# A change to a kernel

A Trainium2 kernel in Tile. Each change is traced through the code before it is run; then its result is given, and at the end why.

## The inputs

From the reference program:

~~~python
D_MODEL = 1024
BATCH = 1
SEQ = 512
DEPTH = 2
RG_WIDTH = D_MODEL // 2
RG_BLOCKS = 8
RG_BLOCK = RG_WIDTH // RG_BLOCKS
CONV_WIDTH = 4
RG_C = 8.0
GLA_HEADS = 4
GLA_VDIM = D_MODEL // 2
GLA_KDIM = GLA_VDIM // 2
GLA_HK = GLA_KDIM // GLA_HEADS
GLA_HV = GLA_VDIM // GLA_HEADS
GLA_LOWRANK = 16
GLA_GATE_TAU = 16.0
GLA_CHUNK = 64
EVEN_IN = 2 * RG_WIDTH + 2 * GLA_KDIM + 2 * GLA_VDIM + GLA_LOWRANK
MIX_WIDTH = RG_WIDTH + GLA_VDIM
FOX_HEADS = 16
FOX_HD = D_MODEL // FOX_HEADS
FOX_BLOCK = 128
ODD_IN = 4 * D_MODEL + FOX_HEADS
D_FF = 4 * D_MODEL
N_EVEN = (DEPTH + 1) // 2
N_ODD = DEPTH // 2
ALPHA = (2 * DEPTH) ** 0.25
BETA = (8 * DEPTH) ** -0.25
LN_EPS = 1e-5
RMS_EPS = 1e-6
kernel_name = "hybrid_rglru_gla_fox_deepnorm_adaln"
~~~

The reference program's inputs, by name, type and shape:

~~~text
x: float32 [1, 512, 1024]
c: float32 [1, 1024]
ada_w: float32 [2, 2, 1024, 3072]
ada_b: float32 [2, 2, 3072]
ln_g: float32 [2, 2, 1024]
ln_b: float32 [2, 2, 1024]
ev_w_in: float32 [1, 1024, 2576]
ev_conv_w: float32 [1, 4, 512]
ev_conv_b: float32 [1, 512]
ev_rg_wa: float32 [1, 8, 64, 64]
ev_rg_ba: float32 [1, 512]
ev_rg_wx: float32 [1, 8, 64, 64]
ev_rg_bx: float32 [1, 512]
ev_rg_lam: float32 [1, 512]
ev_gla_w_up: float32 [1, 16, 256]
ev_gla_b_up: float32 [1, 256]
ev_gla_norm_g: float32 [1, 512]
ev_w_out: float32 [1, 1024, 1024]
od_w_in: float32 [1, 1024, 4112]
od_b_f: float32 [1, 16]
od_q_norm_g: float32 [1, 64]
od_k_norm_g: float32 [1, 64]
od_w_out: float32 [1, 1024, 1024]
mlp_w1: float32 [2, 1024, 4096]
mlp_b1: float32 [2, 4096]
mlp_w2: float32 [2, 4096, 1024]
mlp_b2: float32 [2, 1024]
~~~

## The kernel

This version passes the check below. Parts that the changes do not touch are left out, as marked.

~~~python
import math
from contextlib import ExitStack
import concourse.bass as bass
import concourse.tile as tile
from concourse import mybir
from concourse.masks import make_identity
F32 = mybir.dt.float32
F32R = mybir.dt.float32r
BF16 = mybir.dt.bfloat16
I32 = mybir.dt.int32
AF = mybir.ActivationFunctionType
ALU = mybir.AluOpType
AX = mybir.AxisListType
PSUM = bass.MemoryType.PSUM
DRAM = bass.MemoryType.DRAM
P = 128
D = 1024
S = 512
NT = S // P
KC = D // P
DFF = 4096
ALPHA = (2 * 2) ** 0.25
LN_EPS = 1e-5
RMS_EPS = 1e-6
RSQRT_MAGIC = float(0x5F3759DF)
GK = 0.7978845608028654
GC = 0.044715
NEG = -3.0e38
W_BUFS = 4
WS_BUFS = 2
S2_BUFS = 42
PRED = mybir.dt.uint32
WINOGRAD = (1,)
WINO_B = ("B11", "T3", "T1", "T2", "B21", "T4", "B22")
WINO_A = ("A11", "S3", "S1", "S2", "A12", "A22", "S4")
WINO_SRC = {"B11": (0, 0), "T3": (0, 1), "B21": (1, 0), "B22": (1, 1)}
class InOrder:
    def __init__(self, tc, engine, dma=False):
        self._tc, self._engine, self._last, self._dma, self.on = tc, engine, None, dma, False
    def __getattr__(self, name):
        f = getattr(self._engine, name)
        def call(*a, **k):
            x = f(*a, **k)
            if (name == "dma_start") == self._dma:
                if self.on and self._last is not None:
                    self._tc.add_manual_dep(x.ins, self._last.ins.name, mybir.DependencyInfo(
                        mybir.DependencyClass.NoSync, mybir.DependencyReason.DATA), reason="program order")
                self._last = x
            return x
        return call
class Engines:
    def __init__(self, tc):
        nc = tc.nc
        self.sync = InOrder(tc, nc.sync, True)
        self.tensor, self.vector, self.scalar, self.gpsimd = [
            InOrder(tc, e) for e in (nc.tensor, nc.vector, nc.scalar, nc.gpsimd)]
    def order(self, which):
        for c, e in zip("tvsgy", (self.tensor, self.vector, self.scalar, self.gpsimd, self.sync)):
            e.on = c in which
class Trunk:
    def __init__(self, ctx, tc, ins, out):
# ... lines 62 to 64 left out
        pool = lambda name, bufs, **k: ctx.enter_context(tc.tile_pool(name=name, bufs=bufs, **k))
        self.const = pool("const", 1)
        self.tiny = pool("tiny", 4)
        self.wp = pool("wp", W_BUFS)
# ... lines 69 to 75 left out
    def ps(self, name="ps"):
        return self.psum.tile([P, 512], F32, tag="ps", name=name)
    def s2(self, name, dtype=F32):
        return self.sp.tile([P, S], dtype, tag="s2", name=name)
    def u8(self, name, dtype=F32R, shape=(4, S)):
        return self.up.tile([P, *shape], dtype, tag="u8", name=name)
    def setup(self):
        nc, i, c = self.nc, self.i, self.const
        self.ident = c.tile([P, P], F32, name="ident")
        make_identity(self.tc.nc, self.ident)
        self.ones = c.tile([P, P], F32, name="ones")
        nc.vector.memset(self.ones, 1.0)
        self.ones_r = c.tile([P, P], F32R, name="ones_r")
        nc.vector.tensor_copy(self.ones_r, self.ones)
        self.eps = c.tile([P, 1], F32, name="eps")
        nc.gpsimd.memset(self.eps, LN_EPS)
        crow = c.tile([KC, P], F32, name="crow")
# ... lines 93 to 97 left out
        craw = c.tile([P, KC], F32, name="craw")
        nc.vector.tensor_copy(craw, pc[:, :KC])
        th = c.tile([P, KC], F32, name="cth")
        nc.scalar.activation(th, craw, AF.Tanh, scale=0.5)
        nc.vector.tensor_scalar(th, th, 0.5, 0.5, op0=ALU.mult, op1=ALU.add)
        self.cs = c.tile([P, KC], F32, name="cs")
        nc.vector.tensor_tensor(self.cs, th, craw, op=ALU.mult)
        self.cs2 = c.tile([P, KC, 2], F32, name="cs2")
# ... lines 106 to 108 left out
        for n in range(4):
            self.shift[n] = c.tile([P, KC], F32, name=f"shift{n}")
            self.scale1[n] = c.tile([P, KC], F32, name=f"scale{n}")
        self.mod_d = {n: self.dram.tile([1, 2 * D], F32, name=f"modd{n}") for n in range(1, 4)}
        self.gate_d = {2: self.dram.tile([1, D], F32, name="gated2")}
    def ada_bias(self):
        nc, i, c = self.nc, self.i, self.const
        raw = self.braw
        pt = self.ps()
        nc.tensor.transpose(pt[:, :96], raw[:96], self.ident[:96, :96])
        self.colB = c.tile([P, 96], F32, name="colB")
        nc.vector.tensor_copy(self.colB, pt[:, :96])
        self.colB1 = c.tile([P, KC], F32, name="colB1")
        nc.vector.tensor_scalar(self.colB1, self.colB[:, 8:16], 1.0, None, op0=ALU.add)
    def param_loads(self):
        nc, i = self.nc, self.i
        v = lambda a, s: a.rearrange(s, p=P)
        self.rawR, self.rawA = self.s2("rawR")[:, :P], self.s2("rawA")[:, :P]
        nc.gpsimd.memset(self.rawR, 0.0)
        r, L = 0, []
        load = lambda dst, src: L.append(lambda: nc.sync.dma_start(dst, src))
        for k, src in (
            (16, v(i["ev_conv_w"], "e j (c p) -> (e j c) p")),
            (4, v(i["ev_conv_b"], "e (c p) -> (e c) p")),
            (4, v(i["ev_rg_ba"], "e (c p) -> (e c) p")),
            (4, v(i["ev_rg_bx"], "e (c p) -> (e c) p")),
            (4, v(i["ev_rg_lam"], "e (c p) -> (e c) p")),
            (2, v(i["ev_gla_b_up"], "e (c p) -> (e c) p")),
            (4, v(i["ev_gla_norm_g"], "e (c p) -> (e c) p")),
        ):
            load(self.rawR[r:r + k, :], src)
            r += k
        for h in range(2):
            load(self.rawR[38:39, h * 64:h * 64 + 64], i["od_q_norm_g"])
            load(self.rawR[39:40, h * 64:h * 64 + 64], i["od_k_norm_g"])
        load(self.rawR[40:41, :16], i["od_b_f"])
        load(self.rawA[0:32, :], v(i["ln_g"], "l s (c p) -> (l s c) p"))
        load(self.rawA[32:64, :], v(i["ln_b"], "l s (c p) -> (l s c) p"))
        load(self.rawA[64:128, :], v(i["mlp_b1"], "l (c p) -> (l c) p"))
        return L
    def params(self):
# ... lines 150 to 153 left out
        self.colR = c.tile([P, 41], F32, name="colR")
        nc.vector.tensor_copy(self.colR, pt[:, :41])
        self.colA = c.tile([P, P], F32, name="colA")
        nc.vector.tensor_copy(self.colA, pt[:, P:2 * P])
        self.qg8 = c.tile([P, 1], F32, name="qg8")
        nc.vector.tensor_scalar(self.qg8, self.colR[:, 38:39], 0.125, None, op0=ALU.mult)
        self.hng = c.tile([P, 4], F32, name="hng")
        nc.vector.tensor_scalar(self.hng, self.colR[:, 34:38], 0.5, None, op0=ALU.mult)
        self.hba = c.tile([P, 4], F32, name="hba")
        nc.vector.tensor_scalar(self.hba, self.colR[:, 24:28], 0.5, None, op0=ALU.mult)
    def rg_decay(self):
        nc, c = self.nc, self.const
        lam = self.colR[:, 28:32]
        ab, e, s, s2, acc = [c.tile([P, 4], F32, name=f"lam{k}") for k in range(5)]
# ... lines 168 to 181 left out
        self.c8 = c.tile([P, 8], F32, name="c8")
# ... lines 183 to 187 left out
        tiles, rows = {}, {}
        def load(p):
            if p < len(pieces):
                n, cb, r2 = pieces[p]
                w = self.i["ada_w"][n // 2, n % 2]
                tiles[p] = []
                for q in range(2):
                    st = self.s2(f"ast{n}_{cb}_{r2}_{q}")
                    r = 2 * r2 + q
                    nc.sync.dma_start(st, w[r * P:r * P + P, cb * 512:cb * 512 + 512])
                    tiles[p].append(st)
        def halves(acc):
            hi, lo = self.s2("acch", F32R), self.s2("accl", F32R)
            nc.scalar.copy(hi, acc)
            nc.vector.tensor_tensor(lo, acc, hi.bitcast(F32), op=ALU.subtract)
            return hi, lo
# ... lines 204 to 259 left out
    def tick(self, k=1):
        for _ in range(k):
            for a in self.ada:
                next(a, None)
    def step(self, k=1):
        for _ in range(k):
            if self.later:
                self.later.pop(0)()
    def bc(self, src, name):
        t = []
        for h in range(2):
            x = self.s2(f"{name}_{h}")
            self.nc.sync.dma_start(x, src[:, h * 512:h * 512 + 512].broadcast_to([P, 512]))
            t.append(x)
        return t
    def plan_weights(self):
        i = self.i
        L = []
# ... lines 278 to 281 left out
        def alternate(n0):
            for q in range(n0, len(L)):
                if (q - n0) // 2 % 2:
                    self.wsmall.add(q)
        def out(w, n):
            for h in range(2):
                for b in range(2):
                    L.append(("half", w, h, b, n))
# ... lines 290 to 322 left out
    def w_dma(self):
# ... lines 324 to 335 left out
        st = self.wp.tile([P, *shape], F32, tag="ws", bufs=WS_BUFS, name="ws")
# ... lines 337 to 339 left out
    def split(self, src, cols, small, eng=None):
# ... lines 341 to 344 left out
        for q in range(n):
# ... lines 346 to 351 left out
            else:
                hi, lo = [self.wp.tile([P, *shape], F32R, tag=x, name=x) for x in ("wh", "wl")]
# ... lines 354 to 390 left out
    def wino_dma(self, w, r0, which):
# ... lines 392 to 394 left out
        if which in WINO_SRC:
            r, c = WINO_SRC[which]
            st = self.wp.tile([P, 4, 512], F32, tag="ws", bufs=WS_BUFS, name="ws")
            nc.sync.dma_start(st, block(r0 + 512 * r, 512 * c))
        if which == "T3":
            E = [self.s2(f"wE{k}") for k in range(4)]
# ... lines 401 to 405 left out
    def wino_b(self, which, st):
# ... lines 407 to 409 left out
        def halves(src, a):
            hi, lo = [self.wp.tile([P, 2, 512], F32R, tag=x, name=x) for x in ("wh", "wl")]
            if isinstance(src, list):
                for j in range(2):
                    nc.scalar.copy(hi[:, j], src[a + j])
                    sub(lo[:, j], src[a + j], hi[:, j].bitcast(F32))
            else:
                nc.scalar.copy(hi, src[:, a:a + 2, :])
                sub(lo, src[:, a:a + 2, :], hi.bitcast(F32))
            return [(hi[:, j], lo[:, j]) for j in range(2)]
# ... lines 420 to 439 left out
    def w_take(self):
        while self.n_split <= self.n_take:
            self.w_pre()
        r = self.wready.pop(self.n_take)
        self.n_take += 1
        return r
    def mm3(self, ps, terms, first=True, last=True):
        nc = self.nc
        n = len(terms)
        for k, (lh, ll, rh, rl) in enumerate(terms):
            nc.tensor.matmul(ps, lh, rh, start=(first and k == 0), stop=False)
            nc.tensor.matmul(ps, lh, rl, start=False, stop=False)
            nc.tensor.matmul(ps, ll, rh, start=False, stop=(last and k == n - 1))
    def uk(self, k, t0=0, t1=S):
        return (self.uh[k // 4][:, k % 4, t0:t1], self.ul[k // 4][:, k % 4, t0:t1])
    def proj_ch(self, ps, w, t0=0, t1=S):
        self.mm3(ps, [w[k] + self.uk(k, t0, t1) for k in range(KC)])
    def proj_late(self, ps, w, t0, t1):
        nc = self.nc
        for k in range(KC):
            u = self.uk(k, t0, t1)[0]
            nc.tensor.matmul(ps, w[k][0], u, start=(k == 0), stop=False)
            nc.tensor.matmul(ps, w[k][1], u, start=False, stop=False)
        for k in range(KC):
            nc.tensor.matmul(ps, w[k][0], self.uk(k, t0, t1)[1], start=False, stop=(k == KC - 1))
    def proj_tok(self, ps, w, t):
        self.mm3(ps, [self.uk(k, t * P, t * P + P) + w[k] for k in range(KC)])
    def new_u(self):
        self.uh = [self.u8(f"uh{k}") for k in range(2)]
        self.ul = [self.u8(f"ul{k}") for k in range(2)]
    def rsqrt(self, v, n):
        nc = self.nc
        sh = self.tiny.tile([P, n], I32, tag=f"rs_s{n}", name="rs_s")
        nc.vector.tensor_scalar(sh, v.bitcast(I32), 1, None, op0=ALU.logical_shift_right)
        yi = self.tiny.tile([P, n], I32, tag=f"rs_i{n}", name="rs_i")
        nc.vector.tensor_scalar(yi, sh, -1.0, RSQRT_MAGIC - 2.0 ** 31, op0=ALU.mult, op1=ALU.add)
        hv = self.tiny.tile([P, n], F32, tag=f"rs_h{n}", name="rs_h")
        nc.vector.tensor_scalar(hv, v, 0.5, None, op0=ALU.mult)
        y = self.tiny.tile([P, n], F32, tag=f"rs_y{n}", name="rs_y")
        t = self.tiny.tile([P, n], F32, tag=f"rs_t{n}", name="rs_t")
# ... lines 480 to 486 left out
    def stats(self, z):
        nc = self.nc
        st = self.tiny.tile([P, 2, 6], F32, tag="st", name="st")
        for h in range(2):
            nc.vector.bn_stats(st[:, h], z[h])
        mv = self.tiny.tile([P, 2], F32, tag="mv", name="mv")
        nc.vector.bn_aggr(mv, st)
        sd = self.tiny.tile([P, 2], F32, tag="sd2", name="sd")
        nc.scalar.activation(sd[:, 0:1], mv[:, 1:2], AF.Sqrt, bias=self.eps)
        nc.vector.reciprocal(sd[:, 1:2], sd[:, 0:1])
        return mv[:, 0:1], sd[:, 1:2]
    def normalize(self, z):
        nc = self.nc
        mu, r = self.stats(z)
        nc.vector.tensor_scalar(z[0], z[0], mu, r, op0=ALU.subtract, op1=ALU.mult)
        nc.vector.tensor_scalar(z[1], z[1], mu, r, op0=ALU.subtract, op1=ALU.mult)
    def to_u(self, z, t, G, B):
        nc = self.nc
        tok = slice(t * P, t * P + P)
        for h in range(2):
            pt = self.ps("pt")
            for k in range(4):
                nc.tensor.transpose(pt[:, k * P:k * P + P], z[h][:, k * P:k * P + P], self.ident)
            uf = self.s2("u32")
            u = uf.rearrange("p (k t) -> p k t", k=4)
            for k in range(4):
                kc = 4 * h + k
                if h == 0:
                    nc.scalar.activation(u[:, k], pt[:, k * P:k * P + P], AF.Identity,
                                         scale=G[:, kc:kc + 1], bias=B[:, kc:kc + 1])
                else:
                    nc.vector.tensor_scalar(u[:, k], pt[:, k * P:k * P + P], G[:, kc:kc + 1], B[:, kc:kc + 1],
                                            op0=ALU.mult, op1=ALU.add)
            nc.scalar.copy(self.uh[h][:, :, tok], u)
            nc.gpsimd.tensor_tensor(self.ul[h][:, :, tok], u, self.uh[h][:, :, tok].bitcast(F32), op=ALU.subtract)
    def mod_load(self, n):
        self.mod_rows = self.s2(f"modr{n}")[:16, :P]
        self.nc.sync.dma_start(self.mod_rows, self.mod_d[n].rearrange("o (r p) -> (o r) p", p=P))
    def fold(self, n):
        nc = self.nc
        pt = self.ps("pmod")
        nc.tensor.transpose(pt[:, :16], self.mod_rows, self.ident[:16, :16])
        nc.vector.tensor_tensor(self.shift[n], pt[:, 0:8], self.colB[:, n * 24:n * 24 + 8], op=ALU.add)
        nc.vector.tensor_tensor(self.scale1[n], pt[:, 8:16], self.colB[:, n * 24 + 8:n * 24 + 16], op=ALU.add)
        nc.vector.tensor_scalar(self.scale1[n], self.scale1[n], 1.0, None, op0=ALU.add)
        G = self.tiny.tile([P, KC], F32, tag="G", bufs=2, name="G")
        B = self.tiny.tile([P, KC], F32, tag="B", bufs=2, name="B")
        g = self.colA[:, (n - 1) * 8:n * 8]
        b = self.colA[:, 32 + (n - 1) * 8:32 + n * 8]
        nc.vector.tensor_tensor(G, g, self.scale1[n], op=ALU.mult)
        nc.vector.tensor_tensor(B, b, self.scale1[n], op=ALU.mult)
        nc.vector.tensor_tensor(B, B, self.shift[n], op=ALU.add)
        return G, B
    def residual_rows(self, n):
        nc, i = self.nc, self.i
        l, s = (n - 1) // 2, (n - 1) % 2
        A = self.bc(i["ln_g"][l, s:s + 1, :], f"rA{n}")
        B = self.bc(i["ln_b"][l, s:s + 1, :], f"rB{n}")
        for h in range(2):
            nc.gpsimd.tensor_scalar(A[h], A[h], ALPHA, 1.0, op0=ALU.mult, op1=ALU.mult)
            nc.gpsimd.tensor_scalar(B[h], B[h], ALPHA, 1.0, op0=ALU.mult, op1=ALU.mult)
        return A, B
    def residuals(self, n, X):
        nc = self.nc
        rows = []
        def some(t, h):
            if not rows:
                rows.extend(self.residual_rows(n))
            nc.gpsimd.tensor_tensor(X[t][h], X[t][h], rows[0][h], op=ALU.mult)
            nc.gpsimd.tensor_tensor(X[t][h], X[t][h], rows[1][h], op=ALU.add)
        self.later += [lambda t=t, h=h: some(t, h) for t in range(NT) for h in range(2)]
    def load_x(self, src):
        X = [[self.s2(f"X{t}_{h}") for h in range(2)] for t in range(NT)]
        for h in range(2):
            for t in range(NT):
                self.nc.sync.dma_start(X[t][h], src[t * P:t * P + P, h * 512:h * 512 + 512])
        return X
    def start(self):
        nc, i = self.nc, self.i
        win = i["ev_w_in"][0]
        ada = i["ada_w"][0, 0]
        self.setup()
        self.new_u()
        acc_ps = [self.ps(f"pst{m}") for m in range(5)]
        pz = self.ps("pz")
        AST, XS, WST, mods, hl, pts, pcs = {}, {}, {}, {}, {}, {}, {}
        GROUPS = [(0,), (1,), (2, 3), (4, 5), (6,), (7,)]
        of = {kc: n for n, g in enumerate(GROUPS) for kc in g}
        def load(n):
            g = GROUPS[n]
            k0, w = g[0] * P, len(g) * P
            nr = KC // len(g)
            AST[n] = []
            for r0 in range(0, KC, nr):
                t = self.u8(f"ast{k0}_{r0}", F32, (2, nr, w))
                for z in range(2):
                    nc.sync.dma_start(t[:, z], ada[r0 * P:(r0 + nr) * P, z * D + k0:z * D + k0 + w]
                                      .rearrange("(r p) f -> p r f", p=P))
                AST[n] += [t[:, :, r] for r in range(nr)]
        def load_x(n):
            g = GROUPS[n]
            k0, w = g[0] * P, len(g) * P
            XS[n] = []
            nt = NT // len(g)
            for b in range(len(g)):
                xs = self.s2(f"x{k0}").rearrange("p (t f) -> p t f", t=nt)
                nc.sync.dma_start(xs, i["x"][0, b * nt * P:(b + 1) * nt * P, k0:k0 + w]
                                  .rearrange("(t p) f -> p t f", p=P))
                XS[n].append(xs)
        def load_w(kc):
            wst = self.wp.tile([P, 2, 640], F32, tag="ws", bufs=WS_BUFS, name="ws")
            nc.sync.dma_start(wst, win[kc * P:kc * P + 256, 0:640].rearrange("(k p) f -> p k f", p=P))
            WST[kc] = WST[kc + 1] = wst
        def sums(n):
            w, zs = len(GROUPS[n]) * P, slice(0 if n else 1, 2)
            ma = [self.s2(f"mod{n}")[:, 0:2 * w].rearrange("p (z f) -> p z f", z=2) for _ in range(2)]
            for r in range(KC):
                m, src, c = ma[r % 2][:, zs], AST[n][r][:, zs], self.cs[:, r:r + 1]
                if r < 2:
                    nc.vector.tensor_scalar(m, src, c, None, op0=ALU.mult)
                else:
                    nc.vector.scalar_tensor_tensor(m, src, c, m, op0=ALU.mult, op1=ALU.add)
            nc.vector.tensor_tensor(ma[0][:, zs], ma[0][:, zs], ma[1][:, zs], op=ALU.add)
            mods[n] = ma[0]
        def columns(n):
            pc, m = self.ps("pc"), mods.pop(n)
            for q, kc in enumerate(GROUPS[n]):
                for z in range(2):
                    c0 = 4 * q + 2 * z
                    if n or z:
                        nc.tensor.matmul(pc[:, c0:c0 + 2], m[:, z, q * P:q * P + P], self.ones[:, 0:2],
                                         start=True, stop=True)
                    else:
                        for r in range(KC):
                            nc.tensor.matmul(pc[:, c0:c0 + 2], AST[n][r][:, z], self.cs2[:, r],
                                             start=(r == 0), stop=(r == KC - 1))
                pcs[kc] = pc, 4 * q
        def transposed(kc):
            n = of[kc]
            nt, f = NT // len(GROUPS[n]), (kc - GROUPS[n][0]) * P
            pts[kc] = self.ps("pt")
            for t in range(NT):
                nc.tensor.transpose(pts[kc][:, t * P:t * P + P], XS[n][t // nt][:, t % nt, f:f + P], self.ident)
        def modulate(kc):
            pc, c0 = pcs.pop(kc)
            sc, sh = self.scale1[0][:, kc:kc + 1], self.shift[0][:, kc:kc + 1]
            nc.scalar.activation(sh, pc[:, c0:c0 + 1], AF.Identity, bias=self.colB[:, kc:kc + 1])
            nc.scalar.activation(sc, pc[:, c0 + 2:c0 + 3], AF.Identity, bias=self.colB1[:, kc:kc + 1])
            u = self.s2("u32")
            nc.scalar.activation(u, pts.pop(kc), AF.Identity, scale=sc, bias=sh)
            uh, ul = self.uk(kc)
            nc.scalar.copy(uh, u)
            nc.gpsimd.tensor_tensor(ul, u, uh.bitcast(F32), op=ALU.subtract)
            if kc + 1 < KC:
                split(kc + 1)
        def split(kc):
            wst = WST[kc]
            hi = self.wp.tile([P, 640], F32R, tag="wh", name="wh")
            nc.scalar.copy(hi, wst[:, kc % 2])
            lo = self.wp.tile([P, 640], F32R, tag="wl", name="wl")
            nc.gpsimd.tensor_tensor(lo, wst[:, kc % 2], hi.bitcast(F32), op=ALU.subtract)
            hl[kc] = (hi, lo)
        def gemm(kc, part):
            hi, lo = hl.pop(kc) if part else hl[kc]
            uh, ul = self.uk(kc)
            a, z = kc == 0, kc == KC - 1
            ms = [slice(m * P, m * P + P) for m in range(5)]
            if part == 0:
                for m in range(5):
                    nc.tensor.matmul(acc_ps[m], hi[:, ms[m]], uh, start=a, stop=False)
            else:
                for m in range(5):
                    nc.tensor.matmul(acc_ps[m], lo[:, ms[m]], uh, start=False, stop=False)
                nc.tensor.matmul(pz[:32], wzs[:, kc, :], uh, start=a, stop=False)
                for m in range(5):
                    nc.tensor.matmul(acc_ps[m], hi[:, ms[m]], ul, start=False, stop=z)
                nc.tensor.matmul(pz[:32], wzs[:, kc, :], ul, start=False, stop=z)
        load(0)
        load_x(0)
        load_w(0)
        self.ada_bias()
        wz = self.const.tile([P, KC, 16], F32, name="wz")
        nc.sync.dma_start(wz, win[:, 2560:2576].rearrange("(k p) f -> p k f", p=P))
        load(1)
        load_x(1)
        nc.order("tsvy")
        load(2)
        load_x(2)
        load_w(2)
        sums(0)
        transposed(0)
        columns(0)
        split(0)
        modulate(0)
        wzs = self.const.tile([P, KC, 32], F32R, name="wzs")
        nc.vector.tensor_copy(wzs[:, :, 0:16], wz)
        nc.vector.tensor_tensor(wzs[:, :, 16:32], wz, wzs[:, :, 0:16].bitcast(F32), op=ALU.subtract)
        sums(1)
        load(3)
        load_x(3)
        load_w(4)
        sums(2)
        for f in self.param_loads():
            f()
        load(4)
        load(5)
        load_x(4)
        load_x(5)
        sums(3)
        for kc in range(KC):
            n = of[min(kc + 1, KC - 1)]
            new = kc + 1 < KC and GROUPS[n][0] == kc + 1
            if kc == 2:
                load_w(6)
                sums(4)
            if kc == 4:
                sums(5)
                self.w_dma()
            gemm(kc, 0)
            if kc + 1 < KC:
                transposed(kc + 1)
                if new:
                    columns(n)
                modulate(kc + 1)
            gemm(kc, 1)
        nc.order("tsv")
        self.w_pre()
        nc.order("")
        self.params()
        self.rg_decay()
        return acc_ps, pz
    def even(self):
        nc, tc, i, s2 = self.nc, self.tc, self.i, self.s2
        acc_ps, pz = self.start()
        self.ada = [self.ada_steps([(1, 0), (0, 4), (1, 1)], "g", False),
                    self.ada_steps([(1, 2), (0, 5), (1, 3)], "v", False)]
        wraw, wuh, wup = s2("wraw")[:96, 0:256], s2("wuh", F32R)[:96, 0:256], s2("wup", F32R)[:96, 0:256]
        for h in range(6):
            nc.sync.dma_start(wraw[16 * h:16 * h + 16, :], i["ev_gla_w_up"][0])
        nc.gpsimd.tensor_copy(wuh, wraw)
        nc.gpsimd.tensor_copy(wup, wraw)
        nc.gpsimd.tensor_tensor(wup[32:64], wraw[32:64], wuh[32:64].bitcast(F32), op=ALU.subtract)
        EA, EB, VV, SS = [self.u8(x, F32) for x in ("EA", "EB", "VV", "SS")]
        WG = [EB[:, 2 + m].rearrange("p (q f) -> p q f", q=4) for m in range(2)]
        for m, nm in enumerate(("ev_rg_wa", "ev_rg_wx")):
            src = i[nm][0].rearrange("(q two) a b -> two a q b", two=2)
            nc.gpsimd.memset(WG[m], 0.0)
            for h in range(2):
                nc.sync.dma_start(WG[m][h * 64:h * 64 + 64, :, h * 64:h * 64 + 64], src[h])
        rmask = s2("rmask")
        nc.gpsimd.memset(rmask, 1.0)
        nc.gpsimd.memset(rmask.rearrange("p (n t) -> p n t", t=64)[:, :, 0:1], 0.0)
        cm = self.const.tile([P, P], PRED, name="cm")
        cf = s2("cf")[:, 0:P]
        nc.gpsimd.memset(cf, 1.0)
        nc.gpsimd.affine_select(out=cf, in_=cf, pattern=[[1, P]], compare_op=ALU.is_ge,
                                fill=0.0, base=0, channel_multiplier=-1)
        nc.gpsimd.memset(cf[0:64, 64:128], 0.0)
        cmb = cm.rearrange("p (o t) -> p o t", o=1).broadcast_to([P, 2, P])
        zs = s2("zs", F32R)
        nc.scalar.copy(zs[0:32], pz[:32])
        nc.vector.tensor_tensor(zs[64:96], pz[:32], zs[0:32].bitcast(F32), op=ALU.subtract)
        nc.scalar.copy(zs[32:64], pz[:32])
        E1, E2, E3, dec = [], [], [], []
        def decays():
            py = self.ps("py"), self.ps("py")
            y, ay = [s2("y"), s2("y")], [s2("ay"), s2("ay")]
            for m in range(2):
                nc.tensor.matmul(py[m], wup[:, m * P:m * P + P], zs[:96], start=True, stop=True)
            nc.order("s")
            for m in range(2):
                nc.scalar.activation(y[m], py[m], AF.Identity, bias=self.colR[:, 32 + m:33 + m])
                nc.scalar.activation(ay[m], py[m], AF.Abs, bias=self.colR[:, 32 + m:33 + m])
            for m in range(2):
                nc.scalar.activation(ay[m], ay[m], AF.Exp, scale=-1.0)
            for m in range(2):
                nc.scalar.activation(ay[m], ay[m], AF.Ln, bias=1.0)
            nc.order("")
            for m in range(2):
                sf = s2("s")
                s = sf.rearrange("p (n t) -> p n t", t=64)
                nc.vector.scalar_tensor_tensor(y[m], y[m], 0.0, ay[m], op0=ALU.min, op1=ALU.subtract)
                nc.vector.tensor_tensor_scan(sf, rmask, y[m], 0.0, op0=ALU.mult, op1=ALU.add)
                e1, e2, e3f = EA[:, m], EA[:, 2 + m], EB[:, m]
                e3 = e3f.rearrange("p (n t) -> p n t", t=64)
                nc.gpsimd.tensor_tensor(e3, s[:, :, 63:64].broadcast_to([P, 8, 64]), s, op=ALU.subtract)
                nc.scalar.activation(e1, sf, AF.Exp, scale=1.0 / 16.0)
                nc.scalar.activation(e2, sf, AF.Exp, scale=-1.0 / 16.0)
                dd = self.const.tile([P, 8], F32, name=f"dec{m}")
                nc.scalar.activation(dd, s[:, :, 63], AF.Exp, scale=1.0 / 16.0)
                nc.scalar.activation(e3f, e3f, AF.Exp, scale=1.0 / 16.0)
                E1.append(e1)
                E2.append(e2)
                E3.append(e3f)
                dec.append(dd)
        XC, RA, RB, RX = {}, {}, {}, {}
        def conv(ch):
            xc, pt = s2("xc"), acc_ps[ch]
            cw = lambda j: self.colR[:, 4 * j + ch:4 * j + ch + 1]
            nc.scalar.activation(xc, pt, AF.Identity, scale=cw(3), bias=self.colR[:, 16 + ch:17 + ch])
            for j in range(3):
                d = 3 - j
                nc.vector.scalar_tensor_tensor(xc[:, d:], pt[:, 0:S - d], cw(j), xc[:, d:],
                                               op0=ALU.mult, op1=ALU.add)
            XC[ch] = xc
        def rg_gates(ch):
            xc = XC[ch]
            pa, px = self.ps("pa"), self.ps("px")
            nc.tensor.matmul(pa, WG[0][:, ch, :], xc, start=True, stop=True)
            nc.tensor.matmul(px, WG[1][:, ch, :], xc, start=True, stop=True)
            r, ti, T, a2 = s2("rr"), s2("ti"), s2("T"), s2("a2")
            RA[ch], RB[ch], RX[ch] = s2("RA"), s2("RB"), xc
            ab = s2("ab")
            nc.scalar.activation(ab, pa, AF.Abs, bias=self.colR[:, 20 + ch:21 + ch])
            nc.vector.tensor_scalar(r, pa, self.colR[:, 20 + ch:21 + ch], 0.0, op0=ALU.add, op1=ALU.min)
            nc.scalar.activation(ab, ab, AF.Tanh, scale=0.5)
            nc.scalar.activation(r, r, AF.Exp)
            nc.scalar.activation(ti, px, AF.Tanh, scale=0.5, bias=self.hba[:, ch:ch + 1])
            nc.vector.scalar_tensor_tensor(r, ab, 1.0, r, op0=ALU.add, op1=ALU.mult)
            nc.vector.scalar_tensor_tensor(RX[ch], ti, 1.0, xc, op0=ALU.add, op1=ALU.mult)
            nc.scalar.activation(RA[ch], r, AF.Exp, scale=self.c8[:, ch:ch + 1])
            nc.scalar.activation(T, r, AF.Tanh, scale=self.c8[:, 4 + ch:5 + ch])
            nc.gpsimd.tensor_tensor(a2, RA[ch], RA[ch], op=ALU.mult)
            nc.vector.scalar_tensor_tensor(RB[ch], a2, 1.0, T, op0=ALU.add, op1=ALU.mult)
        gel = {}
        def gelu(ch, pt):
            y2, g = s2("y2"), s2("gel")
            nc.scalar.activation(y2, pt, AF.Square)
            nc.gpsimd.tensor_scalar(y2, y2, GC, 1.0, op0=ALU.mult, op1=ALU.add)
            nc.vector.tensor_tensor(y2, y2, pt, op=ALU.mult)
            nc.scalar.activation(y2, y2, AF.Tanh, scale=GK)
            nc.vector.scalar_tensor_tensor(g, y2, 1.0, pt, op0=ALU.add, op1=ALU.mult)
            gel[ch] = g
        qd, kd, ke = {}, {}, {}
        pq = [self.ps("pq") for _ in range(2)]
        pk = {}
        W = {}
        def q_proj(m):
            if m == 0:
                W["q"] = self.w_take()
            self.proj_ch(pq[m], W["q"][m])
        def q_decay():
            for m in range(2):
                qd[m] = s2(f"qd{m}")
                nc.vector.scalar_tensor_tensor(qd[m], pq[m], 0.125, E1[m], op0=ALU.mult, op1=ALU.mult)
        def k_proj(m):
            if m == 0:
                W["k"] = self.w_take()
            pk[m] = self.ps("pk")
            self.proj_ch(pk[m], W["k"][m])
        def k_decay(m):
            kd[m], ke[m] = s2(f"kd{m}"), s2(f"ke{m}")
            nc.vector.tensor_tensor(kd[m], pk[m], E2[m], op=ALU.mult)
            nc.vector.tensor_tensor(ke[m], pk[m], E3[m], op=ALU.mult)
        V = [VV[:, t] for t in range(NT)]
        KE, kts = {}, {}
        def ke_t(t):
            pt = self.ps("pke")
            for m in range(2):
                nc.tensor.transpose(pt[:, m * P:m * P + P], ke[m][:, t * P:t * P + P], self.ident)
            if t % 2 == 0:
                kts[t // 2] = s2(f"ket{t}")
            kt = kts[t // 2][:, (t % 2) * 256:(t % 2) * 256 + 256]
            nc.scalar.copy(kt, pt[:, 0:256])
            KE[t] = kt
        AT, on = {}, {}
        AT2 = [s2(f"at{t}") for t in range(NT)]
        for t in range(NT):
            nc.gpsimd.memset(AT2[t], 0.0)
        def scores(t):
            at2 = AT2[t]
            for par in range(2):
                d0 = par * 64
                pa = self.ps("pat")
                for m in range(2):
                    nc.tensor.matmul(pa[:, m * P:m * P + P], kd[m][d0:d0 + 64, t * P:t * P + P],
                                     qd[m][d0:d0 + 64, t * P:t * P + P], start=True, stop=True)
                at = at2[:, par * 256:par * 256 + 256].rearrange("p (m t) -> p m t", m=2)
                nc.vector.copy_predicated(at, cmb, pa[:, 0:256].rearrange("p (m t) -> p m t", m=2))
                AT[t, par] = at
        def v_proj(q):
            w2, t = q // 4, q % 4
            if t == 0:
                W["v"] = self.w_take()
            pt = self.ps("pv")
            self.proj_tok(pt[:, 0:256], W["v"], t)
            nc.scalar.copy(V[t][:, w2 * 256:w2 * 256 + 256], pt[:, 0:256])
        sg = {}
        def silu(q):
            if q % 2 == 0:
                W["g"] = self.w_take()
            pt = self.ps("pg")
            self.proj_ch(pt, W["g"][q % 2])
            tg, g = s2("tg"), s2("sg")
            nc.scalar.activation(tg, pt, AF.Tanh, scale=0.5)
            nc.vector.scalar_tensor_tensor(g, tg, 1.0, pt, op0=ALU.add, op1=ALU.mult)
            sg[q] = g
        ST = [SS[:, n // 2, (n % 2) * 256:(n % 2) * 256 + 256].rearrange("p (m v) -> p m v", m=2) for n in range(8)]
        nc.gpsimd.memset(ST[0], 0.0)
        def states(t0):
            chunks = [n for n in range(2 * t0, 2 * t0 + 4) if n < 7]
            pts = [self.ps("pkv") for _ in range(2)]
            at = lambda n, m: pts[n % 2][:, (n // 2 - t0) * 256 + m * P:(n // 2 - t0) * 256 + m * P + P]
            for par in range(2):
                for n in chunks[par::2]:
                    r0 = par * 64
                    for h in range(4):
                        m, d0 = h // 2, (h % 2) * 64
                        nc.tensor.matmul(at(n, m)[d0:d0 + 64], KE[n // 2][r0:r0 + 64, h * 64:h * 64 + 64],
                                         V[n // 2][r0:r0 + 64, h * P:h * P + P], start=True, stop=True)
            for n in chunks:
                for m in range(2):
                    nc.vector.scalar_tensor_tensor(ST[n + 1][:, m], ST[n][:, m], dec[m][:, n:n + 1], at(n, m),
                                                   op0=ALU.mult, op1=ALU.add)
        def outs(t):
# ... lines 902 to 924 left out
        def norms(t0):
            ss = ssq[t0 // 2]
            nc.vector.tensor_scalar(ss, ss, 1.0 / 128.0, RMS_EPS, op0=ALU.mult, op1=ALU.add)
            r = self.rsqrt(ss, 8)
            for q in range(2):
                x = on[t0 + q].rearrange("p (h v) -> p h v", h=4)
                rb = r[:, 4 * q:4 * q + 4].rearrange("p (h o) -> p h o", o=1).broadcast_to([P, 4, P])
                nc.vector.tensor_tensor(x, x, rb, op=ALU.mult)
        mixh = [self.u8(f"mh{k}") for k in range(2)]
        mixl = [self.u8(f"ml{k}") for k in range(2)]
        def put(k, f):
            nc.scalar.copy(mixh[k // 4][:, k % 4], f)
            nc.vector.tensor_tensor(mixl[k // 4][:, k % 4], f, mixh[k // 4][:, k % 4].bitcast(F32), op=ALU.subtract)
        def rg_put(ch):
            f = s2("rgo")
            nc.vector.scalar_tensor_tensor(f, RB[ch], 0.5, gel[ch], op0=ALU.mult, op1=ALU.mult)
            put(ch, f)
        def rg_sqrt():
            nc.order("s")
            for ch in range(4):
                nc.scalar.activation(RB[ch], RB[ch], AF.Sqrt, scale=0.25)
            nc.order("")
            for ch in range(4):
                nc.gpsimd.tensor_tensor(RX[ch], RX[ch], RB[ch], op=ALU.mult)
        def rg_scan():
            for ch in range(4):
                nc.vector.tensor_tensor_scan(RB[ch], RA[ch], RX[ch], 0.0, op0=ALU.mult, op1=ALU.add)
        ssq = [self.tiny.tile([P, 8], F32, tag="ss8", name="ss") for _ in range(2)]
        def yr(ch):
            if ch == 1:
                W["y"] = self.w_take() + self.w_take()
            pt = self.ps("pyr")
            self.proj_ch(pt, W["y"][ch - 1])
            gelu(ch, pt)
            rg_put(ch)
        def gla_put(h):
            pt = self.ps("pot")
            for t in range(NT):
                b = ((h % 2) * 2 + h // 2) * P
                nc.tensor.transpose(pt[:, t * P:t * P + P], on[t][:, b:b + P], self.ident)
            f = s2("glo")
            nc.vector.scalar_tensor_tensor(f, pt, self.hng[:, h:h + 1], sg[h], op0=ALU.mult, op1=ALU.mult)
            put(4 + h, f)
        steps = dict(q=q_proj, D=decays, c=conv, M=lambda: nc.vector.tensor_copy(cm, cf), p=self.w_pre, t=self.tick,
                     Q=q_decay, k=k_proj, K=k_decay, G=lambda: gelu(0, acc_ps[4]), v=v_proj, R=rg_gates, e=ke_t, s=scores,
# ... lines 970 to 1006 left out
        def rest(t):
            self.to_u(X[t], t, G, Bc)
            if t == 3:
                self.residuals(n + 1, X)
        return X, rest
    def mlp(self, l, X, rest, last):
# ... lines 1013 to 1113 left out
                def product(k, h, c=slice(0, 512)):
                    self.mm3(out(h, c), [(hh[:, k, tok], hl[:, k, tok]) + tuple(w[:, c] for w in ws[k][h])],
                             k == 0, k == 3)
# ... lines 1117 to 1149 left out
        if l in WINOGRAD:
            acc = {}
            for g in range(0, 6, 2):
                H = [up(g, True)[0], None]
# ... lines 1154 to 1161 left out
            Y = [[acc["C11", t], acc["D12", t]] for t in range(2)] + [[acc["D21", t], acc["Q7", t]] for t in range(2)]
# ... lines 1163 to 1167 left out
        else:
            Y = [[self.s2(f"Y{t}_{h}") for h in range(2)] for t in range(NT)]
# ... lines 1170 to 1175 left out
        if last:
            g = self.bc(i["ln_g"][1, 1:2, :], "fg")
            bb = self.bc(i["ln_b"][1, 1:2, :], "fb")
            def after(t):
# ... lines 1180 to 1182 left out
                st = self.tiny.tile([P, len(cols), 6], F32, tag=f"st{len(cols)}", name="st")
                for q, (h, c) in enumerate(cols):
                    nc.vector.bn_stats(st[:, q], part(X[t], h, c))
                mv = self.tiny.tile([P, 2], F32, tag="mv", name="mv")
                nc.vector.bn_aggr(mv, st)
                mu = mv[:, 0:1]
                sd = self.tiny.tile([P, 3], F32, tag="sd", name="sd")
# ... lines 1190 to 1211 left out
        def mid(t):
            if t >= 2:
                self.to_u(X[t - 2], t - 2, G, Bc)
        def after(t):
            if t == 0:
                self.new_u()
            self.normalize(X[t])
            for h in range(2):
                nc.sync.dma_start(self.xd[t * P:t * P + P, h * 512:h * 512 + 512], X[t][h])
        down(nb - 1, *prev, mid=mid, after=after, byhalf=True)
        return lambda t: self.to_u(X[t], t, G, Bc)
    def fox(self, rest):
        nc, tc, i, s2 = self.nc, self.tc, self.i, self.s2
        win = i["od_w_in"][0]
        OG, QK, ST, VS, DM, PR, PT, GT = [], {}, {}, {}, {}, {}, {}, {}
# ... lines 1227 to 1232 left out
            def unit(t):
                pt = self.ps("pfv")
                self.proj_tok(pt[:, 0:256], w, t)
                if t == 0:
                    self.w_pre()
                hi, lo = split[:, t, :, 0, :], split[:, t, :, 1, :]
                nc.scalar.copy(hi, heads(pt[:, 0:256]))
                nc.vector.tensor_tensor(lo, heads(pt[:, 0:256]), hi.bitcast(F32), op=ALU.subtract)
            return unit
        def qk_units(j, m):
# ... lines 1243 to 1245 left out
            ssq = self.tiny.tile([P, 16], F32, tag="ssq", name="ssq")
# ... lines 1247 to 1292 left out
        def forget_weights():
            wf = s2("wf")[:, 0:P].rearrange("p (k f) -> p k f", k=KC)
            nc.sync.dma_start(wf, win[:, 4 * D:4 * D + 16].rearrange("(k p) f -> p k f", p=P))
            ws = s2("wfs", F32R)[:, 0:384].rearrange("p (k f) -> p k f", k=KC)
            nc.gpsimd.memset(ws.bitcast(F32), 0.0)
            nc.vector.tensor_copy(ws[:, :, 0:16], wf)
            nc.vector.tensor_tensor(ws[:, :, 32:48], wf, ws[:, :, 0:16].bitcast(F32), op=ALU.subtract)
            return ws
        def forget():
# ... lines 1302 to 1316 left out
            self.fd = self.dram.tile([16, S], F32, name="fd")
            nc.sync.dma_start(self.fd, F)
            self.Fc = self.const.tile([P, NT, 16], F32, name="Fc")
            def cols():
                pt = self.ps("pft")
                for t in range(NT):
                    nc.tensor.transpose(pt[:, t * 16:t * 16 + 16], F[:, t * P:t * P + P], self.ident[:16, :16])
                nc.vector.tensor_copy(self.Fc.rearrange("p t h -> p (t h)"), pt[:, 0:64])
            return cols
        SEG = [(0, 0), (1, 0), (0, 128), (2, 0)]
        def seg(tiles, t, c0=0, c1=None):
            k, o = SEG[t]
            return tiles[k][:, o + c0:o + (c1 if c1 is not None else (t + 1) * P)]
        def att_decay(h):
            nf = s2("nf")
            nc.sync.dma_start(nf, self.fd[h:h + 1, :].broadcast_to([P, S]))
            dm = [s2("Dm") for _ in range(3)]
            for t in (1, 0, 2, 3):
                nc.gpsimd.tensor_scalar(seg(dm, t), nf[:, 0:(t + 1) * P], -1.0, self.Fc[:, t, h:h + 1],
                                        op0=ALU.mult, op1=ALU.add)
                dg = seg(dm, t, t * P)
                nc.gpsimd.affine_select(out=dg, in_=dg, pattern=[[-1, P]], compare_op=ALU.is_ge,
                                        fill=NEG, base=0, channel_multiplier=1)
            DM[h] = dm
        def att_scores(h):
            q, kh, kl = ST.pop((h, 0)), ST.pop((h, 1)), ST.pop((h, 2))
            dm = DM.pop(h)
            mx = self.tiny.tile([P, 3, 4], F32, tag="mx", name="mx")
# ... lines 1345 to 1357 left out
        def att_norm(h):
            sm, mx = PR[h]
            rc = self.tiny.tile([P, 4], F32, tag="rc", name="rc")
            nc.vector.reciprocal(rc, mx[:, 2])
            for t in (0, 1, 2, 3):
                nc.gpsimd.tensor_scalar(seg(sm, t), seg(sm, t), rc[:, t:t + 1], 1.0, op0=ALU.mult, op1=ALU.mult)
# ... lines 1364 to 1430 left out
        def stream():
            for j in range(1, 4):
                for make in (lambda: qk_units(j, 0), lambda: qk_units(j, 1), lambda: v_units(j)):
                    u = make()
                    for t in range(NT):
                        yield lambda: u(t)
            for j in range(4):
                u = g_units(j)
                for m in range(2):
                    for half in range(2):
                        yield lambda: u(m, half)
        units = stream()
        def run(k=1):
            for _ in range(k):
                f = next(units, None)
                if f:
                    f()
        mix = {}
        def gated(kc):
            x = og(kc)
            nc.vector.scalar_tensor_tensor(x, GT.pop(kc), 1.0, x, op0=ALU.add, op1=ALU.mult)
# ... lines 1452 to 1475 left out
        for h in range(16):
# ... lines 1477 to 1479 left out
            if j == 3:
                if e == 0:
                    self.gates[2] = self.bc(self.gate_d[2], "gate2")
                if e == 1:
                    X = self.load_x(self.xd)
# ... lines 1485 to 1500 left out
    def run(self):
        self.xd = self.dram.tile([S, D], F32, name="xd")
        mix = self.even()
        X, rest = self.mix_out(0, self.load_x(self.i["x"][0]), *mix, (0, 1, 2, 4, 5, 6, 7, 3))
        self.ada = [self.ada_steps([(1, 4), (2, 0), (2, 2), (2, 4), (3, 0), (3, 2)], "g", True),
                    self.ada_steps([(1, 5), (2, 1), (2, 3), (2, 5), (3, 1), (3, 3)], "v", True)]
        rest = self.mlp(0, X, rest, False)
        X, *mix = self.fox(rest)
        X, rest = self.mix_out(1, X, *mix, range(KC))
        self.mlp(1, X, rest, True)
_INS = ["x", "c", "ada_w", "ada_b", "ln_g", "ln_b", "ev_w_in", "ev_conv_w", "ev_conv_b", "ev_rg_wa", "ev_rg_ba",
        "ev_rg_wx", "ev_rg_bx", "ev_rg_lam", "ev_gla_w_up", "ev_gla_b_up", "ev_gla_norm_g", "ev_w_out", "od_w_in",
        "od_b_f", "od_q_norm_g", "od_k_norm_g", "od_w_out", "mlp_w1", "mlp_b1", "mlp_w2", "mlp_b2"]
_OUTS = [((1, 512, 1024), "float32")]
def kernel(**inputs):
# ... lines 1516 to 1520 left out
    for name in _INS:
        a = _np.ascontiguousarray(inputs[name])
        arrays[f"in_{name}_dram"] = a
        args[name] = nc.dram_tensor(f"in_{name}_dram", a.shape, mybir.dt.from_np(a.dtype), kind="ExternalInput").ap()
    outs = []
    for k, (shape, dtype) in enumerate(_OUTS):
        outs.append(nc.dram_tensor(f"out_{k}_dram", shape, mybir.dt.from_np(_np.dtype(dtype)),
# ... lines 1528 to 1534 left out
~~~

## The check

Each version is built for the chip and then run in the instruction-level simulator with its race detector on. The run must end, and the outputs must be finite and agree with the reference within bounds. A version can fail by a data race, a semaphore race, a deadlock, NaN or inf, wrong values, a read of memory that it has not written, or a refusal by the build. The simulator fills memory that was never written with NaN and refuses most reads of bytes that still belong to an earlier tile. Tile gives a tile its slot at its first write; tiles of one tag take their slots in the order in which the code first writes them, while other ready work may be reordered; a deadlock over slots is found when the kernel is built.

## Change 1, to the kernel above

~~~diff
--- before.py
+++ after.py
@@ -686,8 +686,6 @@
         load_x(3)
         load_w(4)
         sums(2)
-        for f in self.param_loads():
-            f()
         load(4)
         load(5)
         load_x(4)
@@ -698,6 +696,8 @@
             new = kc + 1 < KC and GROUPS[n][0] == kc + 1
             if kc == 2:
                 load_w(6)
+                for f in self.param_loads():
+                    f()
                 sums(4)
             if kc == 4:
                 sums(5)
~~~

### Trace

1. Hunks.
- Hunk 1 removes the `param_loads()` call and its loop from between `sums(2)` and `load(4)`. It touches `rawR`, `rawA` (tag `s2`, `S2_BUFS = 42`), one GpSimd memset and 15 DMAs on `nc.sync`.
- Hunk 2 puts the same lines inside the `kc` loop at `kc == 2`, after `load_w(6)` (tag `ws`, `WS_BUFS = 2`) and before `sums(4)`.

2. How often does the block run? `kc` runs 0 to 7 and `if kc == 2` holds once. The loads number 7 + 4 + 1 + 3 = 15, with the same rows as before: `rawR[0:38]`, 38, 39, 40 and `rawA[0:128]`. Operands, shapes and engines are unchanged.

3. Is anything read before it is written? `self.rawR` and `self.rawA` are set at `kc == 2`. No printed line in `gemm`, `transposed`, `columns`, `modulate`, `split` or `sums` names them. `modulate` reads `colB` and `colB1`, which come from `self.braw` in `ada_bias`. `self.params()` is called after the loop ends. Its first lines are left out, as are parts of `w_dma` and `w_pre`, but all three are called after `kc == 2`. `nc.gpsimd.memset(self.rawR, 0.0)` still precedes the loads in code, so Tile records the write-after-write edge.

4. New order on the sync queue. `nc.order("tsvy")` chains every `dma_start` to the one before it. The chain is now `load_w(4)`, `load(4)`, `load(5)`, `load_x(4)`, `load_x(5)`, `load_w(6)`, 15 param loads, then the DMA of `self.w_dma()` at `kc == 4`. The param loads now sit behind `load_w(6)`.

5. What does `load_w(6)` need? A `ws` slot. `load_w(0)` and `load_w(2)` take the two slots. `load_w(4)` needs the slot of `WST[0]`, freed after `split(1)`. `load_w(6)` needs the slot of `WST[2]`, freed after `split(3)`. `split(3)` is traced in `modulate(2)` at `kc == 1`, ahead of the moved block. Its scalar copy and GpSimd subtract read `wst` and `hi` only, and neither depends on `rawR` or `rawA`. So `load_w(6)` can issue and the param loads follow.

6. Does the tag order of `s2` close a cycle? First writes of `s2` tiles follow code order. The new order near the block is `x` tiles of groups 4 and 5, `mod3` twice, `u32` for `modulate(1)` and `modulate(2)`, `rawR`, `rawA`, `mod4` twice, `u32` for `modulate(3)`.
- - `rawR` is first written by the memset, which beside its place in that order needs only a slot.
- `rawA` is first written by `load(self.rawA[0:32, :], ...)`, the 13th param load, behind `load_w(6)`.
- `mod4`, and `u32` of `modulate(3)`, therefore follow that DMA.
- A cycle needs `load_w(6)` to depend on `sums(4)` or `modulate(3)`. By step 5 it depends on `split(3)`, which stands on the ordered scalar chain before `modulate(3)`. That scalar work needs `pts[2]` and `pcs[2]` from `transposed(2)` and `columns(2)`, traced at `kc == 1`, and `wh`/`wl` slots freed by earlier `gemm` calls. Every edge points to earlier code, so no loop forms.

7. What is delayed behind the param loads? `w_dma()` at `kc == 4` needs the slot of `WST[4]`, freed after `split(5)` in `modulate(4)` at `kc == 3`. That follows `modulate(3)`, which follows `rawA`'s first write, which stands earlier in the sync chain than `w_dma`'s transfer. The direction agrees with code order. `split(6)` and `split(7)` read `WST[6]`, loaded ahead of the param loads. The last trip, `kc == 7`, runs only `gemm(7, 0)` and `gemm(7, 1)`.

8. Neighbours on GpSimd. `"g"` is not in `"tsvy"`, so no manual chain binds the memset. In code it lies between the subtract of `split(3)` and the `ul` subtract of `modulate(3)`. It writes only `rawR`, which neither neighbour touches. If scheduled earlier, it blocks nothing, since beside its place in the tag order of `s2` it needs a slot only.

9. Slot count for `s2`. Tiles allocated in `start`: `x` 1+1+2+2+1+1 = 8, `mod` 6 × 2 = 12, `u32` 8, raw 2, possibly `braw` (its line is left out): at most 31 printed or named, under 42 with no reuse. The total is the same as before, and the two raw tiles live for a shorter time.

10. Removed place. `load(4)` now follows `load_w(4)` directly. The removed DMAs into `rawR` carried the wait on the memset, which moves with them. `load(4)` and `load(5)` need `u8` slots freed by `sums` and `columns` of earlier groups on the vector and tensor chains; `sums(0)` to `sums(2)` and `columns(0)` do not depend on the raw tiles. `load_x(4)` and `load_x(5)` now take their `s2` slots without following `rawA`, which removes an edge. Semaphores are generated by Tile from the traced accesses, and the diff holds no manual increment or wait.

11. Weighing. No read moves ahead of its write, no operand changes, no space grows. The riskiest new edge is `rawA`'s first write behind `load_w(6)` with `mod4` and `u32` behind it; it is closed by `split(kc + 1)` in `modulate(2)`, which frees the `ws` slot at `kc == 1`. A deadlock at build is the only remote risk. The version should build, run to the end and give the same values.

Verdict before the run: it passes the check (chance of passing: 93 in 100).

### Result

The version passed the check. It also gave the right result on a Trainium2 chip.

## Why change 1 passed

A near version deadlocked:

~~~text
DeadlockException: Deadlock detected!
Tile ws_255 (needed by I-256, InstDMACopy from kernel.py::43) is waiting for a slot of tag 'ws' (without tag= or offset=, a tile's tag is its name) of pool 'wp' (bufs=2); all of that tag's slots are held by ws_155, ws_221.
If the tiles on a line above must be live at the same time, raise bufs= for their tag or give some of them another tag.
  line 1529, in kernel: with tile.TileContext(nc, schedule_with_timeline_sim=True) as tc:
~~~

From that version to this one:

~~~diff
--- before.py
+++ after.py
@@ -692,11 +692,11 @@
         load_x(5)
         sums(3)
-        load_w(6)
-        for f in self.param_loads():
-            f()
         for kc in range(KC):
             n = of[min(kc + 1, KC - 1)]
             new = kc + 1 < KC and GROUPS[n][0] == kc + 1
             if kc == 2:
+                load_w(6)
+                for f in self.param_loads():
+                    f()
                 sums(4)
             if kc == 4:
~~~

The weakest place is the `ws` tag, which has `WS_BUFS = 2` slots, on a sync queue that `nc.order("tsvy")` chains in program order. `load_w(6)` is the fourth `ws` tile and needs a slot that `split(3)` frees, traced in `modulate(2)` at `kc == 1`. This version keeps it under `if kc == 2:`, so all `s2` tiles of that work come before `rawA`.

The near version puts `load_w(6)` and the param loads before the loop. The check's rule decides it: tiles of one tag are first written in code order. `rawA` is first written by a DMA chained behind `load_w(6)`, so `u32` of `modulate(1)` follows it. With `"s"` ordered, the copy in `split(2)` follows that `u32` write and the copy in `split(3)` follows `modulate(2)`. Both read `WST[2]`; `split(4)` and `split(5)` read `WST[4]` later still. Neither slot is freed before `load_w(6)`, which closes the cycle.

The message names `ws_255`, a DMA waiting for tag `ws` with `bufs=2`, held by `ws_155` and `ws_221`; these are likely `load_w(6)`, `load_w(2)` and `load_w(4)`. The kernel before the change held the param loads before the loop too, but ahead of `load_w(6)`, behind only `load_w(4)`, whose slot `split(1)` in `modulate(0)` frees.

The trace in hindsight. Step 6 decided it, with step 5: it named `rawA`'s first write behind `load_w(6)` and showed that `split(3)` at `kc == 1` frees the slot first. Step 3 is true: `params`, `w_dma` and `w_pre` are all called after `kc == 2`. Recounted, 15 loads, the 13th as `rawA`'s first write, and 8 + 12 + 8 + 2 + 1 = 31 hold. Step 6 is false in one clause, "`wh`/`wl` slots freed by earlier `gemm` calls": pool `wp` has `W_BUFS = 4`, and `split(0)` to `split(3)` take the first four slots of each tag, so none has to be freed. The slip does not change the verdict. Steps 3, 7 and 9 rested on left-out lines of `params`, `w_dma`, `w_pre` and `setup`, and step 10 on the left-out slot count of tag `u8`. The pass settles the doubt of step 11 about a deadlock at build.

To carry over. When a DMA that first writes a tile of a shared tag is moved behind a DMA that waits for a pool slot on a queue chained in program order, check that the work freeing that slot writes no later tile of the shared tag first.
